# A change to a kernel

A Trainium2 kernel in Tile for eight cores. Each change is traced through the code before it is run; then its result is given, and at the end why.

## The inputs

From the reference program:

~~~python
D_MODEL = 1024
BATCH = 1
SEQ = 512
DEPTH = 1
D_MIX = D_MODEL
D_ATTN = D_MIX // 2
D_SSM = D_MIX - D_ATTN
ATTN_HEADS = 4
ATTN_QK_DIM = D_ATTN // (2 * ATTN_HEADS)
ATTN_V_DIM = D_ATTN // ATTN_HEADS
SSM_GROUP_WIDTH = 16
SSM_GROUPS = D_SSM // SSM_GROUP_WIDTH
SSM_STATE = 64
D_IN_PROJ = 3 * D_ATTN + D_SSM
N_EXPERTS = 32
TOP_K = 4
D_FF = D_MODEL
SWIGLU_LIMIT = 7.0
SWIGLU_ALPHA = 1.702
Q_BLOCK = 128
MOE_BLOCK = 128
RMS_EPS = 1e-6
DT_MIN = 1e-3
DT_MAX = 1e-1
MASK_VALUE = -1e30
kernel_name = 'hybrid_diffattn_s5_moe_block'
~~~

The reference program's inputs, by name, type and shape, before any split over the cores:

~~~text
x: bfloat16 [1, 512, 1024]
c: bfloat16 [1, 1024]
w_ada: bfloat16 [1, 1024, 6144]
b_ada: bfloat16 [1, 6144]
norm1_g: bfloat16 [1, 1024]
w_in: bfloat16 [1, 1024, 2048]
lq1: bfloat16 [1, 64]
lk1: bfloat16 [1, 64]
lq2: bfloat16 [1, 64]
lk2: bfloat16 [1, 64]
subln_g: bfloat16 [1, 128]
ssm_a_re: bfloat16 [1, 32, 64]
ssm_a_im: bfloat16 [1, 32, 64]
ssm_log_dt: bfloat16 [1, 32]
ssm_b_re: bfloat16 [1, 32, 64, 16]
ssm_b_im: bfloat16 [1, 32, 64, 16]
ssm_c_re: bfloat16 [1, 32, 16, 64]
ssm_c_im: bfloat16 [1, 32, 16, 64]
ssm_d: bfloat16 [1, 512]
w_glu: bfloat16 [1, 512, 512]
b_glu: bfloat16 [1, 512]
w_out: bfloat16 [1, 1024, 1024]
norm2_g: bfloat16 [1, 1024]
w_router: bfloat16 [1, 1024, 32]
b_router: bfloat16 [1, 32]
w1: bfloat16 [1, 32, 1024, 2048]
b1: bfloat16 [1, 32, 2048]
w2: bfloat16 [1, 32, 1024, 1024]
b2: bfloat16 [1, 32, 1024]
final_g: bfloat16 [1024]
~~~

## The kernel

This version passes the check below. Parts that the changes do not touch are left out, as marked.

~~~python
import math
import concourse.bass as bass
from concourse import mybir
A8 = ("core_a", "core_b", "hbm")
BF = mybir.dt.bfloat16
F32 = mybir.dt.float32
I32 = mybir.dt.int32
ACT = mybir.ActivationFunctionType
OP = mybir.AluOpType
AX = mybir.AxisListType
GROUPS = [list(range(8))]
NEG = -1.0e30
EPS = 1e-6
LAMBDA_INIT = 0.8 - 0.6 * math.exp(0.0)
def input_shard_spec():
    return {
        "w_ada": (None, None, A8),
        "b_ada": (None, A8),
        "ssm_a_re": (None, A8, None),
        "ssm_a_im": (None, A8, None),
        "ssm_log_dt": (None, A8),
        "ssm_b_re": (None, A8, None, None),
# ... lines 23 to 31 left out
def kernel(tc, ins, outs):
# ... lines 33 to 36 left out
    def sync_dep(later, earlier):
        tc.add_manual_dep(
            later.ins, earlier.ins.name,
            mybir.DependencyInfo(mybir.DependencyClass.Sync, mybir.DependencyReason.DATA),
            reason="pace loads",
        )
    vt, vs = nc.vector.tensor_tensor, nc.vector.tensor_scalar
    stt = nc.vector.scalar_tensor_tensor
    with (
        tc.sbuf_pool(name="ew", bufs=2) as ep,
        tc.sbuf_pool(name="keep", bufs=1) as kp,
    ):
        def psum_maker(pool, sizes):
            def make(dt=F32, tag="b"):
                if dt == F32:
                    return pool.tile([128, 512], F32, name="ps" + tag, tag=tag, bufs=sizes[tag])
                return pool.tile([128, 1024], BF, name="pb" + tag, tag=tag, bufs=sizes[tag])
            return make
        ident = kp.tile([128, 128], BF, name="ident")
        onesf = kp.tile([128, 128], F32, name="onesf")
        onesb = kp.tile([128, 128], BF, name="onesb")
        triu = kp.tile([128, 128], BF, name="triu")
        iotab = kp.tile([128, 128], BF, name="iotab")
        nhalf = kp.tile([128, 8], F32, name="nhalf")
        modT = kp.tile([128, 8, 6], F32, name="modT")
        vecs = kp.tile([128, 97], F32, name="vecs")
        x2h = kp.tile([128, 512], F32, name="x2h")
        g2h = kp.tile([128, 512], F32, name="g2h")
        fgh = kp.tile([128, 512], BF, name="fgh")
        b2x = kp.tile([68, 1024], BF, name="b2x")
        pre = kp.tile([128, 8, 512], BF, name="pre", tag="hall")
# ... lines 68 to 70 left out
        gR = kp.tile([128, 8, 4], F32, name="gR")
        def modvec(i):
            return modT[:].rearrange("p a b -> p (a b)")[:, i * 8:(i + 1) * 8]
        wt = {}
        def weight_in(e, pool):
            a = pool.tile([128, 8, 2048], BF, name="w1t", tag="w1t")
            wt[e, 0] = a
            src = ins["w1"][0, e].rearrange("(k p) f -> p k f", p=128)
            return [(a[:, 2 * c:2 * c + 2, :], src[:, 2 * c:2 * c + 2, :]) for c in range(4)]
        def weight_out(e, pool):
            b = pool.tile([128, 8, 1024], BF, name="w2t", tag="w2t")
            wt[e, 1] = b
            src = ins["w2"][0, e].rearrange("(k p) f -> p k f", p=128)
            return [(b[:, 4 * c:4 * c + 4, :], src[:, 4 * c:4 * c + 4, :]) for c in range(2)]
        def issue(chunks, after=None):
            for dst, src in chunks:
                d = nc.sync.dma_start(out=dst, in_=src)
                if after is not None:
                    sync_dep(d, after)
        ENG = mybir.EngineType
# ... lines 91 to 94 left out
        ):
            pst = psum_maker(ppa, {"a": 4, "b": 2, "c": 1, "y": 1})
            identf = ap.tile([128, 128], F32, name="identf")
            wrt = ap.tile([128, 8, 32], BF, name="wrt")
            brb = ap.tile([128, 32], BF, name="brb")
            brbc = ap.tile([128, 32], F32, name="brbc")
            qTr = ap.tile([128, 256], mybir.dt.float32r, name="qTr")
            kT = ap.tile([128, 512], mybir.dt.float32r, name="kT")
            uT = ap.tile([128, 512], BF, name="uT")
            vN = ap.tile([128, 4, 128], BF, name="vN")
            rx = ap.tile([128, 4], F32, name="rx")
            sp = ap.tile([128, 24, 2], F32, name="sp")
            dt_, are, rr, mag, phi, em, s1, c1, sh_, cm1, nr, ni, den, fr, fi, tA, tB, aim, tC, tD = [sp[:, i, :] for i in range(20)]
            cosT = ap.tile([128, 2, 512], BF, name="cosT")
            sinT = ap.tile([128, 2, 512], BF, name="sinT")
            bT = ap.tile([64, 512], BF, name="bT")
            cT = ap.tile([128, 3, 256], BF, name="cT")
            lamsl = ap.tile([128, 2], F32, name="lamsl")
            cbs = ap.tile([128, 768], BF, name="cbs")
            dsk = ap.tile([128, 1], F32, name="dsk")
            mrow = ap.tile([128, 2, 128], BF, name="mrow")
            g2s = ap.tile([128, 4], BF, name="g2s")
            azS = ap.tile([128, 8, 2, 128], BF, name="azS")
            PI = 3.1415925
            def rsq(out, in_, mean):
                vs(out=out, in0=in_, scalar1=mean, scalar2=EPS, op0=OP.mult, op1=OP.add)
                return nc.gpsimd.tensor_tensor(out=out, in0=out, in1=nhalf[:, 0:out.shape[-1]], op=OP.pow)
            with tc.sbuf_pool(name="p1", bufs=1) as p1:
                rowsC = p1.tile([8, 128], BF, name="rowsC")
                rowsA = p1.tile([6, 128], BF, name="rowsA")
                rowsB = p1.tile([14, 128], BF, name="rowsB", tag="rB")
                rows2 = p1.tile([70, 128], BF, name="rows2")
                ldt = p1.tile([2, 2], BF, name="ldt")
                wada = p1.tile([128, 8, 768], BF, name="wada", tag="wada")
                xs = p1.tile([128, 4, 1024], BF, name="xs", tag="xs")
                win = p1.tile([128, 8, 448], BF, name="win", tag="win")
                bn = p1.tile([128, 2, 2, 16], BF, name="bn")
                cn = p1.tile([128, 2, 64], BF, name="cn")
                lq = p1.tile([1, 4, 64], BF, name="lq")
                wsa = ins["w_ada"][0].rearrange("(k p) f -> p k f", p=128)
                wsrc = ins["w_in"][0].rearrange("(k p) f -> p k f", p=128)
                def load_x(c):
                    return nc.sync.dma_start(out=xs[:, 2 * c:2 * c + 2, :],
                                             in_=ins["x"][0, 256 * c:256 * c + 256].rearrange("(b p) f -> p b f", p=128))
# ... lines 139 to 144 left out
                dmy = p1.tile([128, 8], F32, name="dmy")
# ... lines 146 to 157 left out
                czt = p1.tile([128, 1024], BF, name="cz", tag="junk")
# ... lines 159 to 162 left out
                iotat = p1.tile([128, 512], F32, name="iotat")
                nc.gpsimd.iota(iotat[:], pattern=[[1, 512]], base=0, channel_multiplier=0,
                               allow_small_or_imprecise_dtypes=True)
                m2 = p1.tile([128, 2, 4], F32, name="m2")
# ... lines 167 to 178 left out
                cv = p1.tile([128, 8], F32, name="cv")
                chl = p1.tile([128, 8, 2], BF, name="chl")
                cth = p1.tile([128, 8], F32, name="cth")
# ... lines 182 to 186 left out
                mk = p1.tile([128, 4], F32, name="mk")
                pmk = p1.tile([128, 1], F32, name="pmk")
# ... lines 189 to 194 left out
                def gemv(g, ks):
                    for i in range(6):
                        for k in ks:
                            mi = nc.tensor.matmul(pm_[:, 6 * i + 2 * g:6 * i + 2 * g + 2], lhsT=wada[:, k, i * 128:(i + 1) * 128],
                                                  rhs=chl[:, k, :], start=(k == ks[0]), stop=(k == ks[-1]))
                    return mi
# ... lines 201 to 208 left out
                va = p1.tile([128, 6], F32, name="va")
# ... lines 210 to 217 left out
                phii = p1.tile([128, 2], I32, name="phii")
# ... lines 219 to 222 left out
                ca = p1.tile([128, 2], F32, name="ca")
                cai = p1.tile([128, 2], I32, name="cai")
# ... lines 225 to 234 left out
                vb = p1.tile([128, 14], F32, name="vb")
                ms_ = p1.tile([128, 6], F32, name="ms_")
# ... lines 237 to 244 left out
                slg = p1.tile([1, 128], BF, name="slg", tag="rB")
                late = []
                def load(out, in_):
                    late.append((out, in_))
# ... lines 249 to 265 left out
                wout = ep.tile([128, 8, 1024], BF, name="wout", tag="w2t")
# ... lines 267 to 271 left out
                load(out=brb[:], in_=ins["b_router"][0:1, :].to_broadcast([128, 32]))
                issue(late, msi)
                e0 = weight_in(0, ep) + weight_out(0, ep)
                issue([(fgh[:], ins["final_g"][bass.ds(hf * 512, 512)].rearrange("(o f) -> o f", o=1).to_broadcast([128, 512])),
                       (b2x[64:68, :], ins["b2"][0])])
                issue(e0[0:4])
                e1a = weight_in(1, ep)
                cys = {}
                def table(eng, j, off):
                    cy = p1.tile([128, 512], F32, name="cy", tag="cy", bufs=2)
                    cyi = p1.tile([128, 512], I32, name="cyi", tag="cyi", bufs=2)
                    eng.tensor_scalar(out=cy[:], in0=iotat[:], scalar1=phi[:, j:j + 1], scalar2=off, op0=OP.mult, op1=OP.add)
                    eng.tensor_copy(cyi[:], cy[:])
                    eng.tensor_tensor(out=cy[:], in0=cy[:], in1=cyi[:], op=OP.subtract)
                    cys[j, off] = cy
                def table_sin(j, off):
                    dst = cosT if off else sinT
                    nc.scalar.activation(dst[:, j, :], cys[j, off][:], ACT.Sin, scale=2 * PI)
                xT = p1.tile([128, 8, 512], BF, name="xT", tag="xT")
                a1 = p1.tile([128, 8], F32, name="a1")
                ssx = p1.tile([128, 4], F32, name="ssx")
                wmod = p1.tile([128, 8, 768], BF, name="wmod", tag="wada")
                whi, wlo, whu = wmod[:, :, 0:384], wmod[:, :, 384:640], wmod[:, :, 640:768]
                shl = p1.tile([128, 8, 2], BF, name="shl")
                pu = pst(tag="a")
                def square(b):
                    jk = p1.tile([128, 1024], BF, name="junk", tag="junk")
                    nc.scalar.activation(jk[:], xs[:, b, :], ACT.Square, accum_out=ssx[:, b:b + 1])
                def xpose(b):
                    pt = pst(BF)
                    for k in range(8):
                        nc.tensor.transpose(pt[:, k * 128:(k + 1) * 128], xs[:, b, k * 128:(k + 1) * 128], ident[:])
                    nc.vector.tensor_copy(xT[:, :, b * 128:(b + 1) * 128], pt[:].rearrange("p (k f) -> p k f", k=8))
                pwm = pst(tag="y")
                def warm(n, rhs=None):
                    for _ in range(n):
                        nc.tensor.matmul(pwm[:], lhsT=ident[:], rhs=onesb[:].unsqueeze(1).to_broadcast([128, 4, 128]) if rhs is None else rhs, start=True, stop=True)
# ... lines 309 to 324 left out
                bd = p1.tile([128, 4, 64], BF, name="bd")
# ... lines 326 to 354 left out
                shl2 = ap.tile([128, 8, 2], BF, name="shl2")
                nc.vector.tensor_copy(shl2[:, :, 0], modvec(3))
                vt(out=shl2[:, :, 1], in0=modvec(3), in1=shl2[:, :, 0], op=OP.subtract)
                rdg = p1.tile([128, 4, 128], F32, name="rdg", tag="rdg")
# ... lines 359 to 362 left out
                rbc = p1.tile([128, 512], F32, name="rbc")
# ... lines 364 to 370 left out
                def scale_hi(k):
                    nc.scalar.activation(whi[:, k, 0:256], win[:, k, 0:256], ACT.Copy, scale=a1[:, k:k + 1])
                def scale_lo(k):
                    stt(out=wlo[:, k, :], in0=win[:, k, 0:256], scalar=a1[:, k:k + 1], in1=whi[:, k, 0:256],
                        op0=OP.mult, op1=OP.subtract)
# ... lines 376 to 381 left out
                xq = p1.tile([128, 8, 256], BF, name="xq", tag="xq")
                nc.vector.tensor_copy(xq[:, :, 0:128], xT[:, :, bass.ds(hf * 128, 128)])
                nc.vector.tensor_copy(xq[:, :, 128:256], xT[:, :, bass.ds(384 - hf * 128, 128)])
                bt = p1.tile([128, 2, 2, 16], F32, name="bt")
# ... lines 386 to 396 left out
                qub = p1.tile([128, 2], F32, name="qub")
                uf = p1.tile([128, 512], F32, name="uf", tag="uf")
# ... lines 399 to 403 left out
                bu = [p1.tile([128, 2, 512], BF, name=f"bu{j}", tag="bu", bufs=2) for j in range(2)]
                pbu = {}
                def bu_mm(j, i, tag):
                    pbu[j, i] = pst(tag=tag)
                    nc.tensor.matmul(pbu[j, i][:], lhsT=bT[:, i * 256 + j * 128:i * 256 + (j + 1) * 128],
                                     rhs=uT[0:64, :], start=True, stop=True)
                def bu_copy(j, i):
                    nc.scalar.copy(bu[j][:, i, :], pbu[j, i][:])
                def kq(w, k, first, last):
                    nc.tensor.matmul(pk[:], lhsT=w[:, k, 128:256], rhs=xT[:, k, :], start=first, stop=last)
                    nc.tensor.matmul(pq[:, 0:256], lhsT=w[:, k, 0:128], rhs=xq[:, k, :], start=first, stop=last)
# ... lines 415 to 441 left out
                mma = p1.tile([128, 8, 512], BF, name="mma", tag="xs")
                mm = [mma[:, 0:4, :], mma[:, 4:8, :]]
                ww = [p1.tile([128, 2, 512], BF, name=f"ww{j}", tag="cyi", bufs=2) for j in range(2)]
                zz = [p1.tile([128, 2, 512], BF, name=f"zz{j}", tag=("junk", "rdg")[j]) for j in range(2)]
                def rotate(j, eng):
                    for o, (i, tab) in enumerate(((0, cosT), (1, sinT), (1, cosT), (0, sinT))):
                        eng.tensor_tensor(out=mm[j][:, o, :], in0=bu[j][:, i, :], in1=tab[:, j, :], op=OP.mult)
                        if o % 2:
                            eng.tensor_tensor(out=ww[j][:, o // 2, :], in0=mm[j][:, o - 1, :], in1=mm[j][:, o, :],
                                              op=OP.add if o == 1 else OP.subtract)
                def scan(j, i):
                    nc.vector.tensor_tensor_scan(out=zz[j][:, i, :], data0=mag[:, j:j + 1].to_broadcast([128, 512]),
                                                 data1=ww[j][:, i, :], initial=0.0, op0=OP.mult, op1=OP.add)
                PR = ((cosT, 0, 0), (sinT, 0, 2), (sinT, 1, 1), (cosT, 1, 2))
                def emit(j, i, eng):
                    tab, z, cm = PR[i]
                    pr = p1.tile([128, 512], BF, name="pr", tag="pr", bufs=4)
                    eng.tensor_tensor(out=pr[:], in0=zz[j][:, z, :], in1=tab[:, j, :], op=OP.mult)
                    return pr, cm
                def accum(j, i, prc):
                    nc.tensor.matmul(py[:], lhsT=cT[:, prc[1], j * 128:(j + 1) * 128], rhs=prc[0][:],
                                     start=(j == 0 and i == 0), stop=(j == 1 and i == 3))
# ... lines 464 to 468 left out
                vbc = p1.tile([128, 128], F32, name="vbc")
                nc.scalar.copy(vbc[:], pb[:, 128:256])
                cbd = p1.tile([128, 4, 128], BF, name="cbd")
# ... lines 472 to 476 left out
                lp = p1.tile([1, 2, 64], F32, name="lp", tag="lps")
                ls = p1.tile([1, 4], F32, name="ls")
# ... lines 479 to 482 left out
                qT = p1.tile([128, 512], F32, name="qT", tag="uf")
# ... lines 484 to 492 left out
                mbc = p1.tile([128, 3, 1024], F32, name="mbc", tag="wada")
                g1bc, s2bc, a2bc = mbc[:, 0, :], mbc[:, 1, :], mbc[:, 2, :]
                def rowcast_mm(i, half, tag="b"):
                    pr_ = pst(tag=tag)
                    for q in range(4):
                        r = i * 8 + half * 4 + q
                        sel = (ident[:, r:r + 1] if i < 5 else g2s[:, q:q + 1]).to_broadcast([128, 128])
                        for hl in range(2):
                            nc.tensor.matmul(pr_[:, q * 128:(q + 1) * 128], lhsT=sel, rhs=mrow[:, hl, :],
                                             start=(hl == 0), stop=(hl == 1))
                    return pr_
                def rowcast_out(i, half, dst, pr_):
                    sl = slice(half * 512, half * 512 + 512)
                    if i == 4:
                        nc.scalar.activation(dst[:, sl], pr_[:], ACT.Copy, bias=1.0)
                    else:
                        nc.scalar.copy(dst[:, sl], pr_[:])
                units = [(1, 4, 0), (1, 4, 1), (0, 2, 0), (0, 2, 1)]
                dn = {s: ap.tile([128, 8], F32, name=f"dn{s}") for s in range(2)}
                pes, pscs = {}, {}
                pea = p1.tile([128, 4, 512], BF, name="pea", tag="xq")
                def score(s, nk, m):
                    rs = slice(m * 64, m * 64 + 64)
                    psc = pst(tag="a")
                    nc.tensor.matmul(psc[:, 0:nk * 128], lhsT=qTr[rs, s * 128:(s + 1) * 128], rhs=kT[rs, 0:nk * 128],
                                     start=True, stop=False)
                    nc.tensor.matmul(psc[:, (nk - 2) * 128:nk * 128], lhsT=ident[:], rhs=cbs[:, s * 512:s * 512 + 256],
                                     start=False, stop=True)
                    pscs[s, m] = psc
                def warm_to(tile, n):
                    for _ in range(n):
                        nc.tensor.matmul(tile[:], lhsT=ident[:], rhs=onesb[:].unsqueeze(1).to_broadcast([128, 4, 128]),
                                         start=True, stop=True)
                def rowmax(s, nk, m):
                    d = dn[s]
                    nc.vector.tensor_reduce(out=d[:, m:m + 1], in_=pscs[s, m][:, 0:nk * 128], axis=AX.X, op=OP.max)
                    vs(out=d[:, 2 + m:3 + m], in0=d[:, m:m + 1], scalar1=-0.125, scalar2=None, op0=OP.mult)
                def expo(s, nk, m):
                    d = dn[s]
                    pe_ = pea[:, 2 * s + m, :]
                    nc.scalar.activation(pe_[:, 0:nk * 128], pscs[s, m][:, 0:nk * 128], ACT.Exp, scale=0.125,
                                         bias=d[:, 2 + m:3 + m], accum_out=d[:, 4 + m:5 + m])
                    pes[s, m] = pe_
                poss = {}
                def weigh(s, nk, m):
                    if m == 0:
                        poss[s] = pst(tag="a")
                    ptp = pst(BF)
                    pe_ = pes[s, m]
                    for kb in range(nk):
                        nc.tensor.transpose(ptp[:, kb * 128:(kb + 1) * 128], pe_[:, kb * 128:(kb + 1) * 128], ident[:])
                    pT = p1.tile([128, 512], BF, name="pT", tag="pT", bufs=2)
                    nc.scalar.copy(pT[:, 0:nk * 128], ptp[:, 0:nk * 128])
                    return pT
                def weigh_mm(s, nk, m, pT):
                    for kb in range(nk):
                        nc.tensor.matmul(poss[s][:, m * 128:(m + 1) * 128], lhsT=pT[:, kb * 128:(kb + 1) * 128],
                                         rhs=vN[:, kb, :], start=(kb == 0), stop=(kb == nk - 1))
# ... lines 551 to 569 left out
                slf = p1.tile([1, 128], F32, name="slf", tag="lps")
# ... lines 571 to 610 left out
                def combine(s):
                    d = dn[s]
                    po = poss[s]
                    o1 = ap.tile([128, 128], F32, name="o1", tag="o1", bufs=2)
                    nc.scalar.activation(o1[:], po[:, 128:256], ACT.Copy, scale=d[:, 7:8])
                    poss_of[id(o1)], dscale[id(o1)] = po[:, 0:128], d[:, 6:7]
                    oss = ap.tile([128, 4], F32, name="oss", tag="oss", bufs=2)
                    ojk = ap.tile([128, 128], BF, name="ojk", tag="ojk", bufs=2)
                    return o1, oss, ojk
                def combine_sq(o1, oss, ojk):
                    stt(out=o1[:], in0=poss_of[id(o1)], scalar=dscale[id(o1)], in1=o1[:], op0=OP.mult, op1=OP.subtract)
                    nc.scalar.activation(ojk[:], o1[:], ACT.Square, accum_out=oss[:, 0:1])
                def place_a(s, o1, oss, ojk):
                    on = ap.tile([128, 128], BF, name="on", tag="on", bufs=2)
                    vs(out=on[:], in0=o1[:], scalar1=oss[:, 2:3], scalar2=None, op0=OP.mult)
                    pto = pst(BF, tag="b")
                    nc.tensor.transpose(pto[:, 0:128], on[:], ident[:])
                    return pto
                def place_b(s, pto):
                    oT = ap.tile([128, 128], BF, name="oT", tag="oT", bufs=2)
                    vs(out=oT[:], in0=pto[:, 0:128], scalar1=lamsl[:, 1:2], scalar2=None, op0=OP.mult)
                    dst = azS[:, bass.ds(hf * 2, 2), 0, :] if s == 0 else azS[:, bass.ds(6 - hf * 2, 2), 0, :]
                    nc.vector.tensor_copy(dst, oT[:].unsqueeze(1).to_broadcast([128, 2, 128]))
                c1_ = combine(1)
                c0_ = combine(0)
                combine_sq(*c1_)
                combine_sq(*c0_)
                zS4 = azS[:, :, 1, :].rearrange("p (b h) f -> p b h f", h=2)
                yf = p1.tile([128, 512], F32, name="yf", tag="uf")
                yq = p1.tile([128, 512], F32, name="yq", tag="cy", bufs=2)
                HS = [slice(0, 256), slice(256, 512)]
                rsq(c1_[1][:, 2:3], c1_[1][:, 0:1], 1.0 / 128)
                for sl in HS:
                    stt(out=yf[:, sl], in0=uT[:, sl], scalar=dsk[:, 0:1], in1=py[:, sl], op0=OP.mult, op1=OP.add)
                    nc.scalar.activation(yq[:, sl], yf[:, sl], ACT.Square)
                rsq(c0_[1][:, 2:3], c0_[1][:, 0:1], 1.0 / 128)
                def yq_poly(sl):
                    vs(out=yq[:, sl], in0=yq[:, sl], scalar1=0.044715, scalar2=1.0, op0=OP.mult, op1=OP.add)
                    vt(out=yq[:, sl], in0=yq[:, sl], in1=yf[:, sl], op=OP.mult)
                    nc.scalar.activation(yq[:, sl], yq[:, sl], ACT.Tanh, scale=math.sqrt(2.0 / math.pi))
                def zout(i):
                    sl = HS[i]
                    for h in range(2):
                        stt(out=zS4[:, 2 * i:2 * i + 2, h, :], in0=yq[:, sl].rearrange("p (b f) -> p b f", b=2), scalar=1.0,
                            in1=yf[:, sl].rearrange("p (b f) -> p b f", b=2), op0=OP.add, op1=OP.mult)
                yq_poly(HS[0])
                pwm = pst(tag="b")
                warm_to(pwm, 5)
                pto1 = place_a(1, *c1_)
                warm_to(pwm, 2)
                yq_poly(HS[1])
                pto0 = place_a(0, *c0_)
                place_b(1, pto1)
                zout(0)
                place_b(0, pto0)
                zout(1)
                rowcast_out(4, 0, a2bc, ra0)
                rowcast_out(4, 1, a2bc, ra1)
                rg0 = rowcast_mm(2, 0, "c")
                rg1 = rowcast_mm(2, 1)
                psw = pst(tag="y")
                for k in range(8):
                    for hl in range(2):
                        nc.tensor.matmul(psw[:, 0:32], lhsT=shl2[:, k, hl:hl + 1].to_broadcast([128, 128]), rhs=wrt[:, k, :],
                                         start=(k == 0 and hl == 0), stop=(k == 7 and hl == 1))
                rowcast_out(2, 0, g1bc, rg0)
                rowcast_out(2, 1, g1bc, rg1)
                rs0 = rowcast_mm(3, 0)
                rowcast_out(3, 0, s2bc, rs0)
                rs1 = rowcast_mm(3, 1, "c")
                rowcast_out(3, 1, s2bc, rs1)
                rf0 = rowcast_mm(5, 0)
                rowcast_out(5, 0, g2h, rf0)
                vt(out=brbc[:], in0=psw[:, 0:32], in1=brb[:], op=OP.add)
                pwm = pst(tag="y")
                warm_to(pwm, 8)
                for h in range(2):
                    nc.gpsimd.tensor_tensor(out=a2bc[:, h * 512:h * 512 + 512], in0=a2bc[:, h * 512:h * 512 + 512],
                                            in1=n2bc[:, h * 512:h * 512 + 512], op=OP.mult)
                azw = p1.tile([128, 8, 448], BF, name="azR", tag="win")
                azR = azw[:].rearrange("p a b -> p (a b)")[:, 0:2048].rearrange("p (r t f) -> p r t f", r=8, t=2)
                with tc.collective(replica_groups=GROUPS, shared_outs=[azR], sems=1) as cc:
                    inc = cc.remote_dma_broadcast_einops(azR.rearrange("p r t f -> p r (t f)"),
                                                         azS[:].rearrange("p r t f -> p r (t f)"), remote_sem=cc.sems[0],
                                                         rearrange="R p S f -> S p R f")
                    cc.wait_inc(cc.sems[0], inc, acquire=[azR])
                azi = nc.gpsimd.memset(dmy[:, 0:1], 0.0)
                issue(e0[4:6] + e1a[0:1], azi)
                acb = p1.tile([128, 8, 512], BF, name="acb", tag="xs")
                acf = acb.rearrange("p a b -> p (a b)")
                atc, zc, zh, so = [acf[:, i * 512:(i + 1) * 512].rearrange("p (a b) -> p a b", a=4) for i in range(4)]
                hb, tgf, hs = acf[:, 2048:3072], acf[:, 3072:3584], acf[:, 3584:4096]
                tg = tgf.rearrange("p (a b) -> p a b", a=4)
                bgh = ap.tile([128, 4], F32, name="bgh")
                vs(out=bgh[:], in0=vecs[:, 28:32], scalar1=0.5, scalar2=None, op0=OP.mult)
                azR4 = azR.rearrange("p (b h) t f -> p b h t f", h=2)
                vt(out=zc, in0=azR4[:, :, 0, 1, :], in1=azR4[:, :, 1, 1, :], op=OP.add)
                zhi = vs(out=zh, in0=zc, scalar1=0.25, scalar2=None, op0=OP.mult)
                vt(out=atc, in0=azR4[:, :, 0, 0, :], in1=azR4[:, :, 1, 0, :], op=OP.add)
                pmx = [pst(tag="a"), pst(tag="a")]
                for t in range(4):
                    pg = pst(tag="c" if t % 2 else "y")
                    for k in range(4):
                        nc.tensor.matmul(pg[:, 0:128], lhsT=wglu[:, k, t * 128:(t + 1) * 128], rhs=zc[:, k, :],
                                         start=(k == 0), stop=(k == 3))
                    nc.scalar.activation(tg[:, t, :], pg[:, 0:128], ACT.Tanh, scale=0.25, bias=bgh[:, t:t + 1])
                    stt(out=so[:, t, :], in0=tg[:, t, :], scalar=1.0, in1=zh[:, t, :], op0=OP.add, op1=OP.mult)
                for n in range(2):
                    for k in range(4):
                        nc.tensor.matmul(pmx[n][:], lhsT=atc[:, k, :], rhs=wout[:, k, n * 512:(n + 1) * 512],
                                         start=(k == 0), stop=False)
                for n in range(2):
                    for k in range(4):
                        nc.tensor.matmul(pmx[n][:], lhsT=so[:, k, :], rhs=wout[:, 4 + k, n * 512:(n + 1) * 512],
                                         start=False, stop=(k == 3))
                x2t = p1.tile([128, 2048], F32, name="x2t", tag="xT")
                x2, hTf = x2t[:, 0:1024], x2t[:, 1024:2048]
                s2 = ap.tile([128, 4], F32, name="s2")
                hbr = hb
                pth = [pst(BF), pst(BF)]
                hT = p1.tile([128, 2, 512], BF, name="hT", tag="junk")
                plg = pst(tag="c")
                pwm = pst(tag="y")
                lg = ap.tile([128, 32], F32, name="lg")
                SLS = [slice(0, 512), slice(512, 1024)]
                for n in range(2):
                    vt(out=x2[:, SLS[n]], in0=pmx[n][:], in1=g1bc[:, SLS[n]], op=OP.mult)
                    vt(out=x2[:, SLS[n]], in0=x2[:, SLS[n]], in1=xb[:, SLS[n]], op=OP.add)
                    if n == 0:
                        nc.scalar.activation(hTf[:, SLS[0]], x2[:, SLS[0]], ACT.Square, accum_out=s2[:, 0:1])
                    (nc.gpsimd, nc.vector)[n].tensor_tensor(out=a2bc[:, SLS[n]], in0=x2[:, SLS[n]], in1=a2bc[:, SLS[n]], op=OP.mult)
                    nc.scalar.copy(hbr[:, SLS[n]], a2bc[:, SLS[n]])
                    warm_to(pwm, 2 if n else 8)
                    for k in range(4):
                        nc.tensor.transpose(pth[n][:, k * 128:(k + 1) * 128], hbr[:, n * 512 + k * 128:n * 512 + (k + 1) * 128], ident[:])
                stt(out=hTf[:, SLS[1]], in0=x2[:, SLS[1]], scalar=1.0, in1=x2[:, SLS[1]], op0=OP.mult, op1=OP.mult,
                    accum_out=s2[:, 1:2])
                vt(out=s2[:, 2:3], in0=s2[:, 0:1], in1=s2[:, 1:2], op=OP.add)
                rsq(s2[:, 3:4], s2[:, 2:3], 1.0 / 1024)
                for n in range(2):
                    (nc.vector.tensor_copy, nc.scalar.copy)[n](hT[:, n, :], pth[n][:, 0:512])
                    for k in range(4 * n, 4 * n + 4):
                        nc.tensor.matmul(plg[:, 0:32], lhsT=hT[:, k // 4, (k % 4) * 128:(k % 4 + 1) * 128], rhs=wrt[:, k, :],
                                         start=(k == 0), stop=(k == 7))
                warm_to(pwm, 12)
                stt(out=lg[:], in0=plg[:, 0:32], scalar=s2[:, 3:4], in1=brbc[:], op0=OP.mult, op1=OP.add)
                m8 = ap.tile([128, 8], F32, name="m8")
                nm = ap.tile([128, 4], F32, name="nm")
                nc.vector.max(out=m8[:], in_=lg[:])
                vs(out=nm[:, 0:1], in0=m8[:, 0:1], scalar1=-1.0, scalar2=None, op0=OP.mult)
                eg = ap.tile([128, 32], F32, name="eg")
                gt = ap.tile([128, 32], F32, name="gt")
                nc.scalar.activation(eg[:], lg[:], ACT.Exp, bias=nm[:, 0:1])
                stt(out=hs, in0=a2bc[:, bass.ds(hf * 512, 512)], scalar=s2[:, 3:4], in1=s2bc[:, bass.ds(hf * 512, 512)],
                    op0=OP.mult, op1=OP.add)
                stt(out=gt[:], in0=lg[:], scalar=m8[:, 3:4], in1=eg[:], op0=OP.is_ge, op1=OP.mult, accum_out=nm[:, 1:2])
                nc.vector.reciprocal(nm[:, 2:3], nm[:, 1:2])
                vs(out=gt[:], in0=gt[:], scalar1=nm[:, 2:3], scalar2=None, op0=OP.mult)
                hall = kp.tile([128, 8, 512], BF, name="hall", tag="hall")
                with tc.collective(replica_groups=GROUPS, shared_outs=[gR[:], hall[:]], sems=2) as cc:
                    inc1 = cc.remote_dma_broadcast_einops(gR[:], gt[:].rearrange("p (s f) -> p s f", s=8), remote_sem=cc.sems[1],
                                                          rearrange="R p S f -> S p R f")
                    inc0 = cc.remote_dma_broadcast_einops(hall[:], hs, remote_sem=cc.sems[0], repeat="R p f -> S p R f")
                    cc.wait_inc(cc.sems[0], inc0, acquire=[hall[:]])
                    cc.wait_inc(cc.sems[1], inc1, acquire=[gR[:]])
                hi_ = nc.gpsimd.memset(dmy[:, 0:1], 0.0)
                issue(e1a[1:4], hi_)
                vs(out=b2x[64:68, :], in0=b2x[64:68, :], scalar1=2.0, scalar2=None, op0=OP.mult)
                nc.vector.tensor_copy(x2h[:], x2[:, bass.ds(hf * 512, 512)])
        with (
            tc.sbuf_pool(name="mo", bufs=1, reuse_waits="tile") as mp,
            tc.psum_pool(name="psm", bufs=4, reuse_waits="tile") as ppm,
        ):
            pst = psum_maker(ppm, {"a": 4, "b": 3, "c": 1})
            G = mp.tile([128, 4, 4], F32, name="G")
            Gh = mp.tile([128, 16], F32, name="Gh")
            Mb = mp.tile([128, 5, 4], BF, name="Mb")
            gi = nc.vector.tensor_copy(G[:], gR[:].rearrange("p (b h) f -> p b h f", h=2)[:, :, 0, :])
            vs(out=Mb[:, 0:4, :], in0=G[:], scalar1=0.0, scalar2=None, op0=OP.is_gt)
            n_cap = 24
            vs(out=Gh[:], in0=G[:].rearrange("p a b -> p (a b)"), scalar1=0.5, scalar2=None, op0=OP.mult)
            ppos = pst()
            for b in range(4):
                for b_ in range(b):
                    nc.tensor.matmul(ppos[:, 4 * b:4 * b + 4], lhsT=onesb[:], rhs=Mb[:, b_, :], start=(b_ == 0), stop=False)
                nc.tensor.matmul(ppos[:, 4 * b:4 * b + 4], lhsT=triu[:], rhs=Mb[:, b, :], start=(b == 0), stop=True)
            pcn = pst()
            for b in range(4):
                nc.tensor.matmul(pcn[:, 0:4], lhsT=onesb[:], rhs=Mb[:, b, :], start=(b == 0), stop=(b == 3))
            posm = mp.tile([128, 4, 4], F32, name="posm")
            pmf = posm[:].rearrange("p a b -> p (a b)")
            stt(out=pmf, in0=ppos[:, 0:16], scalar=1.0, in1=Mb[:, 0:4, :].rearrange("p a b -> p (a b)"), op0=OP.add, op1=OP.mult)
            vs(out=pmf, in0=pmf, scalar1=-1.0, scalar2=None, op0=OP.add)
            cf = mp.tile([128, 4], F32, name="cf")
            nb = mp.tile([128, 4], F32, name="nb")
            nbi = mp.tile([128, 4], I32, name="nbi")
            cum = mp.tile([128, 4], F32, name="cum")
            ovf = mp.tile([128, 24], F32, name="ovf")
            ovs = mp.tile([128, 24], F32, name="ovs")
            ovt = mp.tile([128, 24], F32, name="ovt")
            ovi = mp.tile([1, 32], I32, name="ovi")
            iof = mp.tile([128, 24], F32, name="iof")
            nc.gpsimd.iota(iof[:], pattern=[[1, 24]], base=0, channel_multiplier=0, allow_small_or_imprecise_dtypes=True)
            vs(out=cf[:], in0=pcn[:, 0:4], scalar1=-128.0, scalar2=0.0, op0=OP.add, op1=OP.max)
            vs(out=cf[:], in0=cf[:], scalar1=31.5, scalar2=1.0 / 64, op0=OP.add, op1=OP.mult)
            nc.vector.tensor_copy(nbi[:], cf[:])
            nc.vector.tensor_copy(nb[:], nbi[:])
            nc.vector.tensor_copy(cum[:, 0:1], nb[:, 0:1])
            for t in range(1, 4):
                vt(out=cum[:, t:t + 1], in0=cum[:, t - 1:t], in1=nb[:, t:t + 1], op=OP.add)
            nc.vector.memset(ovf[:], 0.0)
            vs(out=ovs[:], in0=iof[:], scalar1=64.0, scalar2=128.0, op0=OP.mult, op1=OP.add)
            vs(out=nb[:], in0=nb[:], scalar1=-64.0, scalar2=None, op0=OP.mult)
            for t in range(4):
                vs(out=ovt[:], in0=iof[:], scalar1=cum[:, t:t + 1], scalar2=None, op0=OP.is_ge)
                vt(out=ovf[:], in0=ovf[:], in1=ovt[:], op=OP.add)
                stt(out=ovs[:], in0=ovt[:], scalar=nb[:, t:t + 1], in1=ovs[:], op0=OP.mult, op1=OP.add)
            nc.vector.memset(ovi[:], 0)
            vs(out=ovi[0:1, 0:24], in0=ovf[0:1, :], scalar1=3.0, scalar2=None, op0=OP.min)
            nc.vector.tensor_copy(ovi[0:1, 25:26], cum[0:1, 3:4])
            b1u = mp.tile([128, 4, 16], F32, name="b1u")
            b1g = mp.tile([128, 4, 16], F32, name="b1g")
            nc.gpsimd.tensor_copy(b1g[:].rearrange("p a b -> p (a b)"), vecs[:, 33:97])
            nc.gpsimd.tensor_scalar(out=b1u[:].rearrange("p a b -> p (a b)"), in0=vecs[:, 33:97], scalar1=1.0, scalar2=None, op0=OP.add)
            PT = [mp.tile([128, 512], BF, name=f"PT{e}") for e in range(4)]
            CW = ((0, 320), (320, 192))
            rsX = [mp.tile([128, 8, w], BF, name=f"rsX{c}") for c, (_, w) in enumerate(CW)]
            def combine(c, b, terms, done):
                o, w = CW[c]
                for n in ((0,), (1,)) if c == 0 else ((0, 1),):
                    pc = pst(tag="a")
                    for i, (pt_, y_, K) in enumerate(terms):
                        nc.tensor.matmul(pc[:, 0:w * len(n)], lhsT=pt_[0:K, b * 128:(b + 1) * 128],
                                         rhs=y_[0:K, :].rearrange("p (n f) -> p n f", n=2)[:, n[0]:n[-1] + 1, o:o + w],
                                         start=(i == 0), stop=(i == len(terms) - 1))
                    done(c, slice(2 * b + n[0], 2 * b + n[-1] + 1), pc[:, 0:w * len(n)])
            for c in range(2):
                nc.gpsimd.memset(rsX[c][:], 0.0)
            ys = [mp.tile([128, 1024], BF, name=f"ys{e}") for e in range(4)]
            idf = mp.tile([128, 64], F32, name="idf")
            nc.vector.tensor_copy(idf[:], ident[:, 0:64])
            def dispatch(pcol, gcol, PTe, N, M=None, rows=False):
                oh = mp.tile([128, 4, 128], BF, name="oh", tag="oh", bufs=2)
                og = mp.tile([128, 4, 128], BF, name="og", tag="og", bufs=2)
                xg = mp.tile([128, 8, 128], BF, name="xg", tag="xg", bufs=2)
                for b in range(4):
                    vs(out=oh[:, b, 0:N], in0=iotab[:, 0:N], scalar1=pcol(b), scalar2=None, op0=OP.is_equal)
                for half in range(2):
                    px = pst()
                    if rows:
                        for b in range(4):
                            nc.tensor.matmul(px[0:N, :], lhsT=oh[:, b, 0:N], rhs=hall[:, 2 * b + half, :],
                                             start=(b == 0), stop=(b == 3))
                        xr = mp.tile([128, 512], BF, name="xr", tag="tt", bufs=2)
                        nc.scalar.copy(xr[0:N, :], px[0:N, :])
                        pxt = pst(BF)
                        for q in range(4):
                            nc.tensor.transpose(pxt[:, q * N:(q + 1) * N], xr[0:N, q * 128:(q + 1) * 128], ident[0:N, 0:N])
                        nc.scalar.copy(xg[:, half * 4:half * 4 + 4, 0:N], pxt[:, 0:4 * N].rearrange("p (a b) -> p a b", a=4))
                        continue
                    for q in range(4):
                        for b in range(4):
                            nc.tensor.matmul(px[:, q * N:(q + 1) * N],
                                             lhsT=hall[:, 2 * b + half, q * 128:(q + 1) * 128], rhs=oh[:, b, 0:N],
                                             start=(b == 0), stop=(b == 3))
                    nc.scalar.copy(xg[:, half * 4:half * 4 + 4, 0:N], px[:, 0:4 * N].rearrange("p (a b) -> p a b", a=4))
                for b in range(4):
                    vs(out=og[:, b, 0:N], in0=oh[:, b, 0:N], scalar1=gcol(b), scalar2=None, op0=OP.mult)
                M = M or N
                if M > N:
                    nc.vector.tensor_copy(og[:, :, N:M], GhV)
                ptt = pst(BF)
                for b in range(4):
                    nc.tensor.transpose(ptt[0:M, b * 128:(b + 1) * 128], og[:, b, 0:M], ident[:])
                nc.scalar.copy(PTe[0:M, :], ptt[0:M, 0:512])
                return xg
            def hidden(xg, w1e, bg, bu_, N, rows=False):
                hte = mp.tile([128, 8, 128], BF, name="hte", tag="hte", bufs=2)
                for half in range(2):
                    pga, pup = pst(tag="a"), pst(tag="a")
                    if rows:
                        for z, pz in enumerate((pga, pup)):
                            pr_ = pst()
                            for k in range(8):
                                nc.tensor.matmul(pr_[0:N, :], lhsT=xg[:, k, 0:N],
                                                 rhs=w1e[:, k, z * 1024 + half * 512:z * 1024 + half * 512 + 512],
                                                 start=(k == 0), stop=(k == 7))
                            sr = mp.tile([128, 512], F32, name="sr", tag="ga", bufs=2)
                            nc.vector.tensor_copy(sr[0:N, :], pr_[0:N, :])
                            for q in range(4):
                                nc.tensor.transpose(pz[:, q * N:(q + 1) * N], sr[0:N, q * 128:(q + 1) * 128], idf[0:N, 0:N])
                    for q in range(0 if rows else 4):
                        f = half * 4 + q
                        for k in range(8):
                            nc.tensor.matmul(pga[:, q * N:(q + 1) * N], lhsT=w1e[:, k, f * 128:(f + 1) * 128],
                                             rhs=xg[:, k, 0:N], start=(k == 0), stop=(k == 7))
                        for k in range(8):
                            nc.tensor.matmul(pup[:, q * N:(q + 1) * N], lhsT=w1e[:, k, 1024 + f * 128:1024 + (f + 1) * 128],
                                             rhs=xg[:, k, 0:N], start=(k == 0), stop=(k == 7))
                    ga = mp.tile([128, 512], F32, name="ga", tag="ga", bufs=2)
                    up = mp.tile([128, 512], BF, name="up", tag="up", bufs=2)
                    tt = mp.tile([128, 512], BF, name="tt", tag="tt", bufs=2)
                    for q in range(4):
                        f = half * 4 + q
                        sl = slice(q * N, q * N + N)
                        vs(out=ga[:, sl], in0=pga[:, sl], scalar1=bg(f), scalar2=7.0, op0=OP.add, op1=OP.min)
                        vs(out=up[:, sl], in0=pup[:, sl], scalar1=bu_(f), scalar2=8.0, op0=OP.add, op1=OP.min)
                    nc.scalar.activation(tt[:, 0:4 * N], ga[:, 0:4 * N], ACT.Tanh, scale=0.851)
                    stt(out=ga[:, 0:4 * N], in0=tt[:, 0:4 * N], scalar=1.0, in1=ga[:, 0:4 * N], op0=OP.add, op1=OP.mult)
                    stt(out=hte[:, half * 4:half * 4 + 4, 0:N], in0=up[:, 0:4 * N].rearrange("p (a b) -> p a b", a=4), scalar=-6.0,
                        in1=ga[:, 0:4 * N].rearrange("p (a b) -> p a b", a=4), op0=OP.max, op1=OP.mult)
                return hte
            def output(hte, w2e, yse, N):
                for n in range(2):
                    py_ = pst()
                    for f in range(8):
                        nc.tensor.matmul(py_[0:N, :], lhsT=hte[:, f, 0:N], rhs=w2e[:, f, n * 512:(n + 1) * 512],
                                         start=(f == 0), stop=(f == 7))
                    if n == 0:
                        nc.vector.tensor_copy(yse[0:N, n * 512:(n + 1) * 512], py_[0:N, :])
                    else:
                        nc.scalar.copy(yse[0:N, n * 512:(n + 1) * 512], py_[0:N, :])
            GhV = Gh[:].rearrange("p (b e) -> p b e", e=4)
            SPE, DVE = mybir.EngineType.SP, mybir.EngineType.DVE
            def over_in(i, er, PTo, M=None):
                pm1 = mp.tile([128, 4], F32, name="pm1", tag="pm1")
                gm1 = mp.tile([128, 4], F32, name="gm1", tag="gm1")
                bgo = mp.tile([128, 16], F32, name="bgo", tag="bgo")
                buo = mp.tile([128, 16], F32, name="buo", tag="buo")
                sto = mp.tile([128, 1], F32, name="sto", tag="sto")
                nc.vector.tensor_copy(sto[:], ovs[:, 0:1] if i is None else ovs[:, bass.ds(i, 1)])
                nc.vector.tensor_copy(pm1[:].unsqueeze(2), posm[:, :, bass.ds(er, 1)])
                vs(out=pm1[:], in0=pm1[:], scalar1=sto[:, 0:1], scalar2=None, op0=OP.subtract)
                nc.vector.tensor_copy(gm1[:].unsqueeze(2), GhV[:, :, bass.ds(er, 1)])
                nc.vector.tensor_copy(bgo[:].unsqueeze(1), b1g[:, bass.ds(er, 1), :])
                nc.vector.tensor_copy(buo[:].unsqueeze(1), b1u[:, bass.ds(er, 1), :])
                xgo = dispatch(lambda b: pm1[:, b:b + 1], lambda b: gm1[:, b:b + 1], PTo, 64, M, rows=i is not None)
                return xgo, bgo, buo
            def load_over(ereg, w1o, w2o):
                nc.sync.dma_start(out=w1o[:], in_=ins["w1"][0, bass.ds(ereg, 1)].rearrange("o (k p) f -> p (o k) f", p=128))
                nc.sync.dma_start(out=w2o[:], in_=ins["w2"][0, bass.ds(ereg, 1)].rearrange("o (k p) f -> p (o k) f", p=128))
            with tc.sbuf_pool(name="ep3", bufs=1, reuse_waits="tile") as ep3:
                xg0 = dispatch(lambda b: posm[:, b, 0:1], lambda b: GhV[:, b, 0:1], PT[0], 128)
                issue(weight_out(1, ep), gi)
                w1x = ep3.tile([128, 8, 2048], BF, name="w1t", tag="w1t")
                w2x = ep3.tile([128, 8, 1024], BF, name="w2t", tag="w2t")
                n_over = nc.values_load(ovi[0:1, 25:26], min_val=0, max_val=24)
                with tc.For_i(1, n_over, 1) as it:
                    er = nc.values_load(ovi[0:1, bass.ds(it, 1)], min_val=0, max_val=3)
                    PTx = mp.tile([128, 512], BF, name="PTx", tag="PT4")
                    yx = mp.tile([128, 1024], BF, name="yx", tag="ys4")
                    load_over(er, w1x, w2x)
                    xgx, bgo, buo = over_in(it, er, PTx)
                    htx = hidden(xgx, w1x, lambda f: bgo[:, f:f + 1], lambda f: buo[:, 8 + f:9 + f], 64, rows=True)
                    output(htx, w2x, yx, 64)
                    def add_over(c, sl, pc):
                        rx_ = rsX[c][:, sl, :].rearrange("p a b -> p (a b)")
                        vt(out=rx_, in0=pc, in1=rx_, op=OP.add)
                    for c in range(2):
                        for b in range(4):
                            combine(c, b, [(PTx, yx, 64)], add_over)
                issue(weight_in(2, ep3) + weight_out(2, ep3), gi)
                e_first = nc.values_load(ovi[0:1, 0:1], min_val=0, max_val=3, engines=[SPE, DVE])
                PT.append(mp.tile([128, 512], BF, name="PT4", tag="PT4"))
                ys.append(mp.tile([128, 1024], BF, name="ys4", tag="ys4"))
                nc.gpsimd.tensor_copy(ys[4][64:68, :], b2x[64:68, :])
                units = []
                units.append((xg0, lambda f: b1g[:, 0, f:f + 1], lambda f: b1u[:, 0, 8 + f:9 + f]))
                for e in range(5):
                    N = 128 if e < 4 else 64
                    if e == 3:
                        issue(weight_in(3, ep) + weight_out(3, ep))
                    if e == 4:
                        wt[4, 0] = ep.tile([128, 8, 2048], BF, name="w1t", tag="w1t")
                        wt[4, 1] = ep.tile([128, 8, 1024], BF, name="w2t", tag="w2t")
                        load_over(e_first, wt[4, 0], wt[4, 1])
                    xg_, bg_, bu__ = units[e]
                    hte_ = hidden(xg_, wt[e, 0], bg_, bu__, N)
                    if e > 0:
                        output(*prev)
                    if e < 3:
                        x = dispatch(lambda b: posm[:, b, e + 1:e + 2], lambda b: GhV[:, b, e + 1:e + 2], PT[e + 1], 128)
                        units.append((x, (lambda f, e=e: b1g[:, e + 1, f:f + 1]), (lambda f, e=e: b1u[:, e + 1, 8 + f:9 + f])))
                    elif e == 3:
                        x, bgo, buo = over_in(None, e_first, PT[4], 68)
                        units.append((x, (lambda f: bgo[:, f:f + 1]), (lambda f: buo[:, 8 + f:9 + f])))
                    prev = (hte_, wt[e, 1], ys[e], N)
                output(*prev)
            with tc.sbuf_pool(name="tl", bufs=1, reuse_waits="tile") as tp:
                rsS = [tp.tile([128, 8, w], BF, name=f"rsS{c}") for c, (_, w) in enumerate(CW)]
                rsR = [tp.tile([128, 8, w], BF, name=f"rsR{c}") for c, (_, w) in enumerate(CW)]
                def add_all(c, sl, pc):
                    vt(out=rsS[c][:, sl, :].rearrange("p a b -> p (a b)"), in0=pc,
                       in1=rsX[c][:, sl, :].rearrange("p a b -> p (a b)"), op=OP.add)
                for c in range(2):
                    for b in range(4):
                        combine(c, b, [(PT[e], ys[e], 128 if e < 4 else 68) for e in range(5)], add_all)
                x3 = tp.tile([128, 512], F32, name="x3")
                ssq = tp.tile([128, 4], F32, name="ssq")
                jk2 = tp.tile([128, 512], BF, name="jk2")
                fs = [tp.tile([128, w + 2 * c], BF, name=f"fs{c}") for c, (_, w) in enumerate(CW)]
                fR = [tp.tile([128, 8, w + 2 * c], BF, name=f"fR{c}") for c, (_, w) in enumerate(CW)]
                with tc.collective(replica_groups=GROUPS, shared_outs=[rsR[0][:], rsR[1][:]], sems=2) as cc:
                    inc = [cc.remote_dma_broadcast_einops(rsR[c][:], rsS[c][:], remote_sem=cc.sems[c],
                                                          rearrange="R p S f -> S p R f") for c in range(2)]
                    for c in range(2):
                        cc.wait_inc(cc.sems[c], inc[c], acquire=[rsR[c][:]])
                for c, (o, w) in enumerate(CW):
                    sl = slice(o, o + w)
                    pf = pst()
                    for r in range(8):
                        nc.tensor.matmul(pf[:, 0:w], lhsT=ident[:], rhs=rsR[c][:, r, :], start=(r == 0), stop=(r == 7))
                    vt(out=x3[:, sl], in0=pf[:, 0:w], in1=g2h[:, sl], op=OP.mult)
                    vt(out=x3[:, sl], in0=x3[:, sl], in1=x2h[:, sl], op=OP.add)
                    nc.scalar.activation(jk2[:, sl], x3[:, sl], ACT.Square, accum_out=ssq[:, c:c + 1])
                    vt(out=fs[c][:, 0:w], in0=x3[:, sl], in1=fgh[:, sl], op=OP.mult)
                rt = tp.tile([128, 4], F32, name="rt")
                nc.scalar.activation(rt[:, 0:1], ssq[:, 1:2], ACT.Sqrt)
                vt(out=ssq[:, 2:3], in0=ssq[:, 0:1], in1=ssq[:, 1:2], op=OP.add)
                nc.vector.tensor_copy(fs[1][:, 192:193], ssq[:, 2:3])
                vt(out=fs[1][:, 193:194], in0=ssq[:, 2:3], in1=fs[1][:, 192:193], op=OP.subtract)
                with tc.collective(replica_groups=GROUPS, shared_outs=[fR[0][:], fR[1][:]], sems=2) as cc:
                    inc = [cc.remote_dma_broadcast_einops(fR[c][:], fs[c][:], remote_sem=cc.sems[c], repeat="R p f -> S p R f")
                           for c in range(2)]
                    for c in range(2):
                        cc.wait_inc(cc.sems[c], inc[c], acquire=[fR[c][:]])
                sf = tp.tile([128, 3, 4], F32, name="sf")
                fR4 = [fR[c][:].rearrange("p (b h) f -> p b h f", h=2) for c in range(2)]
                nc.vector.tensor_reduce(out=sf[:, 0, :], in_=fR4[1][:, :, :, 192:194], axis=AX.XY, op=OP.add)
                vs(out=sf[:, 1, :], in0=sf[:, 0, :], scalar1=1.0 / 1024, scalar2=EPS, op0=OP.mult, op1=OP.add)
                nc.scalar.activation(rt[:], sf[:, 1, :], ACT.Sqrt)
                nc.vector.reciprocal(sf[:, 2, :], rt[:])
                of = tp.tile([128, 4, 2, 512], BF, name="of")
                ov = outs[0][0].rearrange("(b p) f -> p b f", p=128)
                def scaled(eng, b, c):
                    o, w = CW[c]
                    if eng is nc.vector:
                        vs(out=of[:, b, :, o:o + w], in0=fR4[c][:, b, :, 0:w], scalar1=sf[:, 2, b:b + 1], scalar2=None, op0=OP.mult)
                    else:
                        nc.scalar.activation(of[:, b, :, o:o + w], fR4[c][:, b, :, 0:w], ACT.Copy, scale=sf[:, 2, b:b + 1])
# ... lines 1051 to 1058 left out
~~~

## The check

Each version is built for the chip and then run in the instruction-level simulator with its race detector on. The run must end, and the outputs must be finite and agree with the reference within bounds. A version can fail by a data race, a semaphore race, a deadlock, NaN or inf, wrong values, a read of memory that it has not written, or a refusal by the build. The simulator fills memory that was never written with NaN and refuses most reads of bytes that still belong to an earlier tile. Tile gives a tile its slot at its first write; tiles of one tag take their slots in the order in which the code first writes them, while other ready work may be reordered; a deadlock over slots is found when the kernel is built. The race detector takes semaphore waits and drains, with what follows from them, as order. Queue order serves between TensorE's matmuls and transposes, except in the row-tile case below; on another engine it does not order a compute instruction's write after an earlier compute instruction's read, whatever the distance. It also counts as data races, when nothing orders them, two engines on one PSUM bank and 32-partition quadrant, reads included; two matmuls from different row tiles of one tiling mode into one bank and quadrant; and two Pool instructions in which different Q7 cores both read or both write the same 16 partitions, the cores being counted from each operand's start partition. A wait on an engine's compute instruction covers its earlier compute instructions. Most reads of SBUF or PSUM bytes last written under another tensor's name are refused, padding included.

## Change 1, to the kernel above

~~~diff
--- before.py
+++ after.py
@@ -695,7 +695,7 @@
                                                          rearrange="R p S f -> S p R f")
                     cc.wait_inc(cc.sems[0], inc, acquire=[azR])
                 azi = nc.gpsimd.memset(dmy[:, 0:1], 0.0)
-                issue(e0[4:6] + e1a[0:1], azi)
+                issue(e0[4:6] + e1a[0:2], azi)
                 acb = p1.tile([128, 8, 512], BF, name="acb", tag="xs")
                 acf = acb.rearrange("p a b -> p (a b)")
                 atc, zc, zh, so = [acf[:, i * 512:(i + 1) * 512].rearrange("p (a b) -> p a b", a=4) for i in range(4)]
@@ -774,7 +774,7 @@
                     cc.wait_inc(cc.sems[0], inc0, acquire=[hall[:]])
                     cc.wait_inc(cc.sems[1], inc1, acquire=[gR[:]])
                 hi_ = nc.gpsimd.memset(dmy[:, 0:1], 0.0)
-                issue(e1a[1:4], hi_)
+                issue(e1a[2:3], hi_)
                 vs(out=b2x[64:68, :], in0=b2x[64:68, :], scalar1=2.0, scalar2=None, op0=OP.mult)
                 nc.vector.tensor_copy(x2h[:], x2[:, bass.ds(hf * 512, 512)])
         with (
~~~

### Trace

1. Diff, in order.
   - Hunk 1: the SP issue list gated on `azi` goes from `e0[4:6] + e1a[0:1]` to `e0[4:6] + e1a[0:2]`. It touches the SP queue, the `ep` tile tag `w1t` of expert 1, and the wait on the Pool memset `azi`.
   - Hunk 2: the SP issue list gated on `hi_` goes from `e1a[1:4]` to `e1a[2:3]`. It touches the same tile and the wait on `hi_`. No shapes, PSUM banks, pools or collective semaphores change.

2. What `e1a` holds. `e1a = weight_in(1, ep)`, and `weight_in` returns `[(a[:, 2 * c:2 * c + 2, :], src[:, 2 * c:2 * c + 2, :]) for c in range(4)]`. That is four pairs: c=0 covers k 0-1, c=1 covers k 2-3, c=2 covers k 4-5, c=3 covers k 6-7. Building the list issues nothing; for these pairs only `issue` calls `nc.sync.dma_start`. `e0` has 4 + 2 = 6 entries, so `e0[4:6]` is the two w2 chunks of expert 0 and is unchanged.

3. Hunk 1: is the earlier issue of `e1a[1]` safe? Its destination is k 2-3 of the expert 1 `w1t` tile. `ep` has `bufs=2`. Expert 0 writes first, by `issue(e0[0:4])`, and takes one slot; expert 1 takes the other, again first written by `e1a[0]`. The slot has no earlier holder among the printed lines, and chunk 1 is disjoint from chunk 0. The source is the input `w1`, which nothing printed writes. `sync_dep(d, after)` puts the wait on `azi` on each DMA. The reader is a matmul in the MoE loop, which Tile makes wait for the DMA. No race or slot cycle arises here; the order of first writes under `w1t` stays expert 0, expert 1, expert 3, expert 4.

4. Hunk 2: which chunks are now issued?
   - Before: `e1a[0:1]` gives 0, `e1a[1:4]` gives 1, 2, 3. All four.
   - After: `e1a[0:2]` gives 0, 1, and `e1a[2:3]` gives only 2. The upper bound of a Python slice is excluded, so index 3 is in neither list.
   Is `e1a[3]` issued anywhere else? Later printed calls are `issue(weight_out(1, ep), gi)`, `issue(weight_in(2, ep3) + weight_out(2, ep3), gi)` and `issue(weight_in(3, ep) + weight_out(3, ep))`. The first is w2 of expert 1; the others make new tiles. No printed line names `e1a` again. The omitted stretches cannot be read, but the two original slices already covered the list exactly once.

5. Is k 6-7 of that tile read? In the expert loop `hidden(xg_, wt[e, 0], bg_, bu__, N)` at e=1 reads `wt[1, 0]`, the tile from `weight_in(1, ep)`; nothing printed rebinds this key. For `rows=False`, q=0, f=0: `for k in range(8)` with `lhsT=w1e[:, k, f * 128:(f + 1) * 128]`. The first trip reads k=0 (chunk 0), a middle trip k=4 (chunk 2), the last k=6 and k=7 (chunk 3, never loaded). The same holds for the up half at columns 1024 onward, and for every f up to 7. The loop runs for e=0..4 unconditionally, so the read does not depend on the routing or on `n_over`.

6. What do those bytes hold? The missing piece is 2 x 2048 x 2 = 8192 bytes per partition. `ep` is opened at the outermost `with`, beside `keep`, and lives through both phases, so `p1`, `mp` and `ep3` tiles do not share its space. Under `w1t` the printed holders are expert 0 (other slot), expert 1, then 3 and 4 later. So at e=1 the bytes have never been written. Could the data be stale but finite? Expert 3's load is written at e == 3 and takes expert 0's slot, so no.

7. Consequence downstream. The simulator's fill is NaN there, and the matmul at k=6 would accumulate it into `pga` for all tokens. The clamp `op1=OP.min` comes only afterwards, so it cannot prevent the faulty operand read. Does anything hang instead? The Tile waits of this matmul cover the DMAs that exist; none waits for the unissued one.

8. Weighing. The earlier `e1a[1]` load is harmless. The dropped `e1a[3]` is certain on every schedule: expert 1's first `hidden` matmul at k=6 is forecast to read unwritten SBUF. NaN spreading onward is the second symptom of the same fault, met after the read itself. The forecast is a failure by a read of memory never written.

Verdict before the run: it reads memory that it has not written, or goes out of bounds (chance of passing: 2 in 100).

### Result

The version read memory that it had not written, or went out of bounds.

~~~text
concourse.bass_interp.WorkerFailure: Worker process crashed during simulation: 1 (exit code 1), 2 (exit code 1), 3 (exit code 1), 4 (exit code 1), 5 (exit code 1), 6 (exit code 1), 7 (exit code 1), 8 (exit code 1)
Worker 1 raised RuntimeError: Attempt to read data for sbuf tensor w1t_336 (id: 70) accessed memory that's uninitialized
(The other workers' errors are in this exception's `raised`, and on stderr.)
~~~

## Trying a fix

Step 4 of the trace found it: `e1a[0:2]` and `e1a[2:3]` leave chunk 3 unissued. The message's `w1t_336` is likely that expert 1 tile, whose k 6-7 step 5 shows being read; its "uninitialized" matches step 6. All eight workers fail alike. A repair must issue `e1a[3]` once, before `hidden` at e=1; the `hi_` list is where it stood.

~~~diff
--- before.py
+++ after.py
@@ -775,5 +775,5 @@
                     cc.wait_inc(cc.sems[1], inc1, acquire=[gR[:]])
                 hi_ = nc.gpsimd.memset(dmy[:, 0:1], 0.0)
-                issue(e1a[2:3], hi_)
+                issue(e1a[2:4], hi_)
                 vs(out=b2x[64:68, :], in0=b2x[64:68, :], scalar1=2.0, scalar2=None, op0=OP.mult)
                 nc.vector.tensor_copy(x2h[:], x2[:, bass.ds(hf * 512, 512)])
~~~

`e1a[0:2]` after `azi` and `e1a[2:4]` after `hi_` cover the four chunks exactly once, so k 6-7 is written before the matmuls of expert 1 read it. The early load of chunk 1 stays. Slots, tile sizes and the order of first writes are those of the passing kernel. The remaining risk is that chunk 1 in flight near the second collective meets something in the left-out lines, which is unlikely. Chance of passing: 96 in 100.

The patched version was refused by the build.

~~~text
(TensorTensor: I-370)Source Kernel "test_kernel:timed_kernel"File "kernel.py",line 285 [INTERNAL_ERROR] [NCC_IBIR766] Instruction I-370 (TensorTensor) cannot run on engine Pool: the Pool engine does not support a mixed int/float TensorTensor (in0=float32, in1=int32). This is an instruction-specific engine requirement. Please check if the opcode is allowed to run on this engine with this exact instruction configuration. - Please open a support ticket at https:/issues/new. You may also be able to obtain more information using the 'XLA_IR_DEBUG' and 'XLA_HLO_DEBUG' environment variables.
~~~

### A second try, on top of the first

The run does not show the first cause wrong: no unwritten read is reported any more, and another refusal, absent from the first message, now shows. Line 285, counted from the printed and left-out lines, is `eng.tensor_tensor(out=cy[:], in0=cy[:], in1=cyi[:], op=OP.subtract)` in `table`. `cy` is F32 and `cyi` is I32, which are the message's in0 and in1. A left-out call likely passes `nc.gpsimd` as `eng`, so Pool gets a mixed int/float TensorTensor. Neither change 1 nor the first patch touches it. A repair must keep the mixed subtraction off Pool. `vt` runs it on VectorE, which converts integer operands to fp32, and needs no further tile. The other printed `nc.gpsimd.tensor_tensor` calls have only float operands.

~~~diff
--- before.py
+++ after.py
@@ -283,5 +283,5 @@
                     eng.tensor_scalar(out=cy[:], in0=iotat[:], scalar1=phi[:, j:j + 1], scalar2=off, op0=OP.mult, op1=OP.add)
                     eng.tensor_copy(cyi[:], cy[:])
-                    eng.tensor_tensor(out=cy[:], in0=cy[:], in1=cyi[:], op=OP.subtract)
+                    vt(out=cy[:], in0=cy[:], in1=cyi[:], op=OP.subtract)
                     cys[j, off] = cy
                 def table_sin(j, off):
~~~

With `vt`, no call of `table` can give Pool the mixed subtraction, and the rounding into `cyi` stays on its engine, so the values should hold. `cycle` counts here are small integers, exact in fp32. Tile orders Pool's writes before the VectorE read, with no new tile or slot order. The risks are a similar mixed instruction in the left-out lines, near `phii` or `cai`, and a changed schedule; both weigh little. Chance of passing: 82 in 100.

The patched version passed the check.

The pass, with both patches in, bears out the cure; it was not run on a chip, and the second hunk was never run alone. "no unwritten read is reported any more" was no evidence at that point: the build refused the first patched version, which gives no simulator result. Only the last run shows the unwritten read gone. "All eight workers fail alike" goes beyond the message too: all eight exit with code 1, but only worker 1's error is printed. Chunk 3 returns to the `hi_` list, and the subtraction in `table` runs on VectorE whatever engine is passed. "`cycle` counts here are small integers" guesses at left-out lines: `phi` is set there, and no printed name is `cycle`. "only float operands" also guesses, since `n2bc` is allocated in none printed.

## Why change 1 failed

The rule that decides the first fault is that the SBUF bytes a matmul multiplies must be written before they are read; it comes from the check. Before the change `e1a[0:1]` and `e1a[1:4]` together issued all four chunks, which protected the read at e=1.

The second rule comes from the build's message: Pool does not support a mixed int/float TensorTensor in this configuration (in0=float32, in1=int32). What kept the unchanged `table` from this refusal in the earlier runs is not shown.

A chip would be harmed by the first fault too: the matmuls over k 6-7 would multiply by whatever bytes SBUF held there instead of expert 1's weights (not run).

The trace in hindsight. The forecast was right. Step 4 decided it by counting the slices against four chunks; step 5 showed the unconditional read at k=6 and 7. Both hold, as does the count of 8192 bytes per partition. The NaN of step 7 was never reached, because the read itself was refused. Step 4 noted that left-out lines could not be read; the result agrees that none of them loads the chunk. The trace did not look at the mixed subtraction in `table`, which the change leaves alone; the patched version differs there too.

To carry over. When a list of load chunks is split over several slices, check that the slices after the edit still cover every index the consumer loop reads, remembering that a Python slice excludes its end.
